# A change to a kernel

A Trainium2 kernel in Tile. Each change is traced through the code before it is run; then its result is given, and at the end why.

## The inputs

From the reference program:

~~~python
D_MODEL = 1024
BATCH = 1
SEQ = 256
DEPTH = 1
CONV_WIDTH = 512
CONV_KERNEL = 31
N_HEADS = 8
QK_NOPE_DIM = 64
QK_ROPE_DIM = 32
V_HEAD_DIM = 64
Q_LORA_RANK = 384
KV_LORA_RANK = 256
ROPE_THETA = 10000.0
Q_BLOCK = 128
QK_HEAD_DIM = QK_NOPE_DIM + QK_ROPE_DIM
MLA_WIDTH = N_HEADS * V_HEAD_DIM
D_FF = 2816
FFN_KERNEL = 3
N_BRANCHES = 2
NORM_EPS = 1e-6
IN_SPLITS = (2 * CONV_WIDTH, Q_LORA_RANK, KV_LORA_RANK, QK_ROPE_DIM, N_BRANCHES * D_MODEL)
D_IN = 2 * CONV_WIDTH + Q_LORA_RANK + KV_LORA_RANK + QK_ROPE_DIM + N_BRANCHES * D_MODEL
DEPTH_2 = 2
CHUNK = 64
RMS_EPS = 1e-6
POOL_WINDOWS = (2, 4, 8, 16)
N_POOL_GROUPS = len(POOL_WINDOWS)
POOL_WIDTH = D_MODEL // 2
POOL_GROUP = POOL_WIDTH // N_POOL_GROUPS
CONV_CH = D_MODEL // 2
CONV_K = 3
MIX_IN0 = POOL_WIDTH + 3 * CONV_CH
HEAD_DIM = 64
N_Q_HEADS = D_MODEL // HEAD_DIM
N_KV_HEADS = 2
Q_PER_KV = N_Q_HEADS // N_KV_HEADS
WINDOW = 128
WINDOW_CHUNKS = -(-WINDOW // CHUNK)
N_BUCKETS = 32
MAX_DISTANCE = 128
def setup_inputs(seed=0):
    out = dict(first_inputs(seed))
    for name, value in second_inputs(seed + 1).items():
        if name != "x":
            out[name + "_2"] = value
    return out
def setup_inputs(seed=0):
    import zlib
    import numpy as np
    out = dict(_drawn_inputs(seed))
    spreads = {}
    factors = {'conv_ln_b': 2.702,
     'q_norm_g': 8.0,
     'kv_norm_g': 3.246,
     'ev_norm_ffn_2': 3.09,
     'od_norm_mix_2': 3.952,
     'od_sinks_2': 64.0,
     'od_b_o_2': 10.242,
     'od_norm_ffn_2': 2.67,
     'final_norm_2': 23.222,
     'od_b_qkv_2': 3.76}
    for name, (base, spread) in spreads.items():
        noise = np.random.default_rng([zlib.crc32(name.encode()), seed]).standard_normal(out[name].shape)
        drawn = base * np.exp(spread * noise) if base else spread * noise
        out[name] = __import__('jax').numpy.asarray(drawn.astype(out[name].dtype))
    for name, factor in factors.items():
        out[name] = (out[name] * factor).astype(out[name].dtype)
    return out
~~~

## The kernel

This version passes the check below. Parts that the changes do not touch are left out, as marked.

~~~python
import math
from collections import deque
from contextlib import ExitStack
import numpy as np
import concourse.bass as bass
import concourse.bacc as bacc
import concourse.tile as tile
from concourse import mybir
from concourse.bass_utils import run_bass_kernel_spmd
F32 = mybir.dt.float32
F32R = mybir.dt.float32r
I32 = mybir.dt.int32
AF = mybir.ActivationFunctionType
ALU = mybir.AluOpType
AX = mybir.AxisListType
PSUM = bass.MemoryType.PSUM
T = 256
D = 1024
KD = 8
FF = 2816
KF = 22
FE = 3584
NE = 8
H1 = 8
EPS = 1e-6
BAND = 384
TWO_PI = 6.283185307179586
C1 = 6.28125
C2 = 0.0019350051879882812
C3 = TWO_PI - C1 - C2
NCAP = 128
EARLY = 0
MANUAL = False
N_MORE = 5
LEAD0 = 8
LEAD1 = 13
N_HALF = 5
AHEAD = 3
NBG = 5
PG = 8
HASTE = 300
CONV_FIRST = 15
BRIEF = {"late_xe", "late_h", "late_ht", "late_o", "hl", "bias", "xqh", "xql", "K", "Q", "gate", "V", "P", "cy", "csq"}
PLAIN = {("conv_in", 0), ("conv_in", 1)} | {("gates", i) for i in range(PG)}
N_MM = 5
N_RAW = 6
N_PAIR = 26
def _tiles(w, cols, k0=0, kn=None):
    kt = w.shape[0] // 128
    kn = kt if kn is None else kn
    v = w.reshape(kt, 128, w.shape[1])[k0:k0 + kn][:, :, cols]
    return np.ascontiguousarray(v.transpose(1, 0, 2)).reshape(128, -1)
def _span(a, n):
    return np.arange(a, a + n)
def _perm_heads():
    return np.concatenate([np.concatenate([_span(64 * i, 64), _span(64 * (8 + i), 64)]) for i in range(8)])
def _dense_chunks():
    out = []
    def full(name, tag, k, starts, n=256):
        for s in starts:
            out.append((name, tag, _span(s, n), 0, k))
    for a in (0, 512, 256, 768):
        full("w_in", "conv_in", 8, [a])
    kr = 1664
    swap = np.concatenate([_span(kr + 16, 16), _span(kr, 16)])
    rope = np.concatenate([_span(kr - 64, 64), _span(kr, 32), swap])
    qkv = np.concatenate([_span(1024, 640), rope])
    for i in range(3):
        out.append(("w_in", "lat", qkv[256 * i:256 * i + 256], 0, 8))
    full("w_in", "gates", 8, [1696 + 256 * i for i in range(EARLY)])
    for half in range(2):
        cols = []
        for h in range(4 * half, 4 * half + 4):
            b = 96 * h
            cols += [_span(b, 96), _span(b + 80, 16), _span(b + 64, 16)]
        out.append(("w_uq", "uq", np.concatenate(cols), 0, 3))
    kn = np.concatenate([_span(128 * h, 64) for h in range(8)])
    vn = kn + 64
    out.append(("w_ukv", "ukv", np.concatenate([kn, vn]), 0, 2))
    full("w_in", "gates", 8, [1696 + 256 * i for i in range(EARLY, 8)])
    full("w_conv_out", "conv_out", 4, [0, 512], 512)
    full("w_mla_out", "mla_out", 4, [0, 512], 512)
    full("w_out", "out1", 8, [0, 256, 512, 768])
    for i in range(11):
        full("w_ffn_up", "ffn1", 8, [256 * i, FF + 256 * i])
    def down(name, tag):
        for c in range(4):
            for k0, kn in ((0, 8), (8, 8), (16, 6)):
                out.append((name, tag, _span(256 * c, 256), k0, kn))
    down("w_ffn_down", "down1")
    full("ev_w_in_2", "ev_in", 8, [0, 256, 1024, 1536, 1280, 1792, 512, 768])
    full("ev_w_out_2", "ev_out", 8, [0, 256, 512, 768])
    for i in range(11):
        full("ev_ffn_gate_2", "ffn2", 8, [256 * i])
        full("ev_ffn_up_2", "ffn2", 8, [256 * i])
    down("ev_ffn_down_2", "down2")
    out.append(("od_w_qkv_2", "kv", _span(1024, 256), 0, 8))
    q = _perm_heads()
    for i in range(4):
        out.append(("od_w_qkv_2", "q", q[256 * i:256 * i + 256], 0, 8))
    full("od_w_o_2", "od_out", 8, [0, 256, 512, 768])
    return out
CHUNKS = _dense_chunks()
SIZES = [len(c[2]) * c[4] for c in CHUNKS]
STARTS = np.concatenate([[0], np.cumsum(SIZES)]).astype(np.int64) * 128
_VECS = [
    ("norm1_g", 8), ("conv_dw_w", 124), ("conv_dw_b", 4), ("conv_ln_g", 4), ("conv_ln_b", 4),
    ("b_conv_out", 8), ("q_norm_g", 3), ("kv_norm_g", 2), ("norm2_g", 8), ("ffn_dw_w", 132),
    ("ffn_dw_b", 44), ("norm_f_g", 8), ("ev_norm_mix_2", 8), ("ev_pool_scale_2", 4),
    ("ev_conv_w_2", 12), ("ev_norm_ffn_2", 8), ("od_norm_mix_2", 8), ("b_q", 8), ("b_kv", 2),
    ("od_b_o_2", 8), ("od_norm_ffn_2", 8), ("od_router_2", 64), ("trig", 3), ("count", 64),
]
POFF = {}
NP = 0
for _n, _c in _VECS:
    POFF[_n] = (NP, _c)
    NP += _c
def _vec(a):
    a = np.asarray(a)
    a = a.reshape(-1, a.shape[-1])
    r, c = a.shape
    return np.ascontiguousarray(a.reshape(r, c // 128, 128).transpose(2, 1, 0)).reshape(128, -1)
def _trig_columns():
    inv = (1.0 / (np.float32(10000.0) ** (np.arange(0, 32, 2, dtype=np.float32) / np.float32(32)))).astype(np.float32)
    p = np.arange(128)
    freq = inv[p % 16]
    turn = np.where(p < 96, 0.25, np.where(p < 112, 0.5, 0.0)).astype(np.float32)
    phase = (turn.astype(np.float64) * TWO_PI).astype(np.float32)
    return np.stack([freq, turn, phase], 1).astype(np.float32)
def _counts():
    t = np.arange(16, dtype=np.float32) + 1
    rows = [np.float32(1.0) / np.minimum(t, np.float32(w)) for w in (2, 4, 8, 16)]
    return np.broadcast_to(np.concatenate(rows).astype(np.float32), (128, 64))
def _buckets():
    nb, ex = 16, 8
    rel = np.arange(BAND) - 255
    n = np.abs(rel)
    nf = np.maximum(n, 1).astype(np.float32)
    large = ex + (np.log(nf / np.float32(ex)) / np.float32(math.log(128 / ex)) * np.float32(nb - ex)).astype(np.int32)
    large = np.minimum(large, nb - 1)
    b = np.where(rel > 0, nb, 0) + np.where(n < ex, n, large)
    return (np.arange(32)[:, None] == b[None, :]).astype(np.float32)
def _at(j, part):
    if part == 4:
        return 6 * j + 8 if j < 6 else 40
    return part + (6 * j - 2 if j else 0)
def _square_consts():
    i = np.eye(128, dtype=np.float32)
    u = np.triu(np.ones((128, 128), np.float32), 1)
    j = np.broadcast_to(np.arange(128, dtype=np.float32), (128, 128))
    return np.concatenate([i, u, j], 1)
def _layout(a):
    g = {n: np.asarray(v) for n, v in a.items()}
    for n, v in g.items():
        if n not in ("x", "positions", "rel_bias_2", "norm_f_g", "final_norm_2"):
            g[n] = v[0]
    wd = np.empty(int(STARTS[-1]), np.float32)
    for (name, _, cols, k0, kn), s, z in zip(CHUNKS, STARTS, SIZES):
        wd[s:s + 128 * z] = _tiles(g[name], cols, k0, kn).reshape(-1)
    o = np.ascontiguousarray(g["od_w_o_2"][_perm_heads()])
    for i, c in enumerate(CHUNKS):
        if c[1] == "od_out":
            wd[STARTS[i]:STARTS[i + 1]] = _tiles(o, c[2]).reshape(-1)
# ... lines 164 to 176 left out
    for n, (s, c) in POFF.items():
        pv[:, s:s + c] = g[n] if n in ("trig", "count") else _vec(g[n])
    return {
        "x_t": np.ascontiguousarray(g["x"][0].reshape(T, 8, 128).transpose(2, 1, 0)).reshape(128, 2048),
# ... lines 181 to 187 left out
class Stream:
    def __init__(self, k, srcs, plain):
        self.k, self.srcs, self.plain, self.wide, self.lead = k, srcs, plain, None, LEAD0
        self.loaded = self.split = self.used = 0
        self.halves = [(i, q) for i, (_, n) in enumerate(srcs) for q in range(1 if i in plain else -(-n // 1024))]
        self.raw, self.parts = {}, {}
    def load(self, upto):
        nc = self.k.nc
        while self.loaded < min(upto, len(self.srcs)):
            i = self.loaded
            ap, n = self.srcs[i]
            more = self.wide is not None and (i - self.wide) % (N_RAW + N_MORE) < N_MORE
            t = (self.k.more if more else self.k.raw).tile([128, 2048], F32, name="raw")
            nc.sync.dma_start(t[:, :n], ap)
            self.raw[i] = t
            self.loaded += 1
    def halve(self):
# ... lines 205 to 213 left out
        hi = self.k.whi.tile([128, 1024], F32R, name="whi")
        lo = self.k.wlo.tile([128, 1024], F32R, name="wlo")
# ... lines 216 to 218 left out
        self.parts.setdefault(i, []).append((hi, lo, n))
    def next(self, kn, held=0):
        i = self.used
        self.load(i + self.lead)
        while self.split < len(self.halves) and (self.halves[self.split][0] <= i or self.ahead(i) < min(AHEAD, N_HALF - 2 - held)):
            self.halve()
        self.used += 1
        cols = self.srcs[i][1] // kn
        out = []
        for hi, lo, n in self.parts.pop(i):
            out += [(hi[:, c:c + cols], lo if lo is None else lo[:, c:c + cols]) for c in range(0, n, cols)]
        return out
    def ahead(self, i):
        return sum(len(v) for j, v in self.parts.items() if j > i)
class Act:
    def __init__(self, tiles):
        self.p = tiles
    def __getitem__(self, i):
        return self.p[i // 2][:, i % 2]
class Body:
    def __init__(self, tc, ctx, aps, dbg=None, stop=None):
        self.tc, self.nc, self.ctx, self.a, self.dbg_aps, self.stop = tc, tc.nc, ctx, aps, dbg or {}, stop
        self.bg = deque()
    def dbg(self, name, act, n=128):
        if name in self.dbg_aps:
            for i, t in enumerate(act.p):
                t = t if t.dtype == F32 else t.bitcast(F32)
                self.nc.gpsimd.dma_start(self.dbg_aps[name][:n, 2 * i:2 * i + 2], t[:n])
    def par(self, name, i=0, n=1):
        s, _ = POFF[name]
        return self.vecs[:, s + i:s + i + n]
    def pair(self, name, dt=F32, shape=(128, 2, 256)):
        return (self.bp if name in BRIEF and self.bp else self.pp).tile(list(shape), dt, name=name, tag="pair")
    def act(self, name, n, dt=F32):
        return Act([self.pair(name, dt) for _ in range(n // 2)])
    def parts(self, name, n=8):
        return self.act(name + "h", n, F32R), self.act(name + "l", n, F32R)
    def row(self, name, shape=(128, 256), dt=F32):
        return self.rp.tile(list(shape), dt, name=name, tag="row")
    def small(self, name, n):
        return self.sm.tile([128, n], F32, name=name, tag=f"s{n}")
    def bank(self, shape=(128, 2, 256), name="mm", bufs=N_MM):
        return self.ps.tile(list(shape), F32, name=name, bufs=bufs)
    def aux(self, shape=(128, 2, 256)):
        return self.bank(shape, "aux", 8 - N_MM)
    def run_bg(self, n=1):
        for _ in range(n):
            while self.bg:
                g = self.bg[0]
                if next(g, "end") == "end":
                    self.bg.popleft()
                    continue
                self.bg.rotate(-1)
                break
    def drain_bg(self):
        while self.bg:
            self.run_bg()
    def mm(self, out, a, b, start, stop):
        self.nc.tensor.matmul(out, a, b, start=start, stop=stop, skip_group_check=True)
    def next(self, kn, held=0):
        self.w = self.st.next(kn, held)
    def mm3(self, ps, kn, nf, x, k0=0, first=True, last=True, c0=0):
        for k, (hi, lo) in enumerate(self.w):
            xh, xl = (None, None) if lo is None else (x[0][k0 + k], x[1][k0 + k])
            for f in range(nf):
                cs = slice(c0 + 128 * f, c0 + 128 * f + 128)
                if lo is None:
                    self.mm(ps[:, f], hi[:, cs], x[2][k0 + k], first and k == 0 and f == 0, last and k == kn - 1)
                    continue
                self.mm(ps[:, f], hi[:, cs], xh, first and k == 0 and f == 0, False)
                self.mm(ps[:, f], hi[:, cs], xl, False, False)
                self.mm(ps[:, f], lo[:, cs], xh, False, last and k == kn - 1)
    def dense(self, x, kn=8, c0=0, new=True, k0=0):
        if new:
            self.next(kn)
        ps = self.bank()
        self.mm3(ps, kn, 2, x, k0, c0=c0)
        return ps
    def halve(self, h, l, src, scale=None):
        nc = self.nc
        if scale is None:
            nc.scalar.activation(h, src, AF.Copy)
            nc.vector.tensor_sub(l, src, h.bitcast(F32))
        else:
            nc.scalar.activation(h, src, AF.Identity, scale=scale)
            nc.vector.scalar_tensor_tensor(l, src, scale, h.bitcast(F32), op0=ALU.mult, op1=ALU.subtract)
    def halve_scaled(self, dst, j, src, name):
        for f in range(2):
            self.halve(dst[0][2 * j + f], dst[1][2 * j + f], src[:, f], self.par(name, 2 * j + f))
    def stat(self):
        return {"acc": self.pair("acc"), "n": 0}
    def stat_add(self, s, v):
        nc = self.nc
        if s["n"] == 0:
            nc.scalar.activation(s["acc"], v, AF.Square)
        else:
            sq = self.pair("sq")
            nc.scalar.activation(sq, v, AF.Square)
            nc.vector.tensor_add(s["acc"], s["acc"], sq)
        s["n"] += 1
    def total(self, tiles):
        ps = self.aux()
        for i, t in enumerate(tiles):
            self.mm(ps[:, 0], self.ones, t, i == 0, i == len(tiles) - 1)
        return ps[:, 0]
    def inv_rms(self, name, ps, n):
        r = self.row(name)
        self.nc.scalar.activation(r, ps, AF.Sqrt, scale=1.0 / n, bias=self.eps)
        self.nc.vector.reciprocal(r, r)
        return r
    def stat_rms(self, name, s, n=D):
        return self.inv_rms(name, self.total([s["acc"][:, 0], s["acc"][:, 1]]), n)
    def both(self, t):
        return t[:, None, :].to_broadcast([128, 2, 256])
    def body(self):
        tc, nc, ctx, a = self.tc, self.nc, self.ctx, self.a
        self.n_raw = N_RAW
        pool = lambda n, b, **kw: ctx.enter_context(tc.tile_pool(name=n, bufs=b, **kw))
        self.cp = pool("cp", 1)
        self.raw, self.whi, self.wlo = pool("rawp", self.n_raw), pool("whip", N_HALF), pool("wlop", N_HALF)
        self.sm, self.rp, self.pp = pool("sm", 8), pool("rp", 8), pool("pp", N_PAIR)
        self.brief = ExitStack()
        self.bp = self.brief.enter_context(tc.tile_pool(name="bp", bufs=4 * N_MORE))
        self.ps = pool("psp", 1, space=PSUM)
        self.dram = pool("dramp", 1, space=bass.MemoryType.DRAM)
        if MANUAL:
            ctx.enter_context(tc.manual_schedule())
        else:
            ctx.enter_context(tc.manual_schedule(engines={mybir.EngineType.SP}))
        wd, we = a["w_dense"], a["w_exp"]
# ... lines 349 to 354 left out
        self.vecs = self.cp.tile([128, NP], F32, name="vecs")
# ... lines 356 to 358 left out
        self.sq = self.cp.tile([128, 384], F32, name="squares")
        nc.gpsimd.dma_start(self.sq, a["squares"])
        self.ident, self.upper, self.iota = (self.sq[:, 128 * i:128 * i + 128] for i in range(3))
        self.ones = self.cp.tile([128, 128], F32, name="ones")
        nc.vector.memset(self.ones, 1.0)
        self.eps = self.cp.tile([128, 1], F32, name="eps")
        nc.vector.memset(self.eps, EPS)
        self.st.load(3)
        self.identr = self.cp.tile([128, 128], F32R, name="identr")
# ... lines 368 to 389 left out
    def trig(self):
        nc = self.nc
        pi = self.row("posi", dt=I32)
        nc.gpsimd.dma_start(pi, self.a["pos"].partition_broadcast(128).rearrange("p a t -> p (a t)"))
        self.tg = self.row("trig")
        ang, n = self.tg, self.row("turns")
        nc.vector.tensor_copy(n, pi)
        nc.vector.tensor_scalar(ang, n, self.par("trig", 0), None, op0=ALU.mult)
# ... lines 398 to 405 left out
    def block1(self):
        nc = self.nc
        u = self.cp.tile([128, 4, 286], F32, name="wide")
# ... lines 409 to 411 left out
        for i in range(2):
            x = self.xn if i else self.xg
            val, gate, z = self.dense(x), self.dense(x), self.pair("z")
            y = u[:, 2 * i:2 * i + 2, 15:271]
            if i == 0:
                nc.vector.tensor_mul(y, val, self.both(self.rstd))
                nc.vector.tensor_mul(z, gate, self.both(self.rstd))
                val, gate = y, z
            nc.scalar.activation(z, gate, AF.Sigmoid)
            nc.vector.tensor_mul(y, val, z)
        lat = self.act("lat", 6)
        kr, t = self.pair("kr"), self.pair("krt")
        for i in range(3):
            p = self.dense(self.xn)
            if i < 2:
                nc.scalar.activation(lat.p[i], p, AF.Copy)
            else:
                nc.scalar.activation(lat[4], p[:, 0], AF.Copy)
                nc.vector.tensor_mul(t[64:96, 0], p[64:96, 1], self.tg[64:96])
                nc.vector.tensor_mul(t[64:96, 1], p[96:, 1], self.tg[96:])
            self.run_bg(2)
        self.K, self.Q = self.act("K", 8), self.act("Q", 8)
# ... lines 434 to 437 left out
        for name, a, b, n in (("q", 0, 3, 384), ("kv", 3, 5, 256)):
# ... lines 439 to 442 left out
            for k in range(a, b):
                nc.vector.scalar_tensor_tensor(lat[k], lat[k], self.par(name + "_norm_g", k - a), r,
                                               op0=ALU.mult, op1=ALU.mult)
                self.halve(lp[0][k], lp[1][k], lat[k])
        gates = self.act("gate", 16)
        self.gate_i = 0
        def gate():
            p = self.dense(self.xn)
            nc.scalar.activation(gates.p[self.gate_i], p, AF.Copy)
            self.gate_i += 1
            self.run_bg(NBG)
        for _ in range(EARLY):
            gate()
        cb = self.both(self.tg)
        for half in range(2):
# ... lines 458 to 472 left out
        V = []
        for b in range(2):
            p = self.bank((128, 512))
            ts = slice(128 * b, 128 * b + 128)
            for k in range(2):
# ... lines 478 to 481 left out
                self.mm(p, kh, lo, False, k == 1)
            V.append(self.pair("V", shape=(128, 512)))
            nc.scalar.activation(V[b], p, AF.Copy)
        self.dbg("Q", self.Q, 96)
# ... lines 486 to 488 left out
        for _ in range(CONV_FIRST):
            next(conv)
        self.bg.append(conv)
        self.bg.append(self.mla(V, o))
        for _ in range(EARLY, 8):
            gate()
        self.drain_bg()
        self.dbg("ch", self.conv[0])
# ... lines 497 to 514 left out
        self.dbg("x1", self.x)
    def project(self, y, gname, bias=None):
        s, xn = self.stat(), self.parts("xn")
        for j in range(4):
            self.residual(j, self.dense(y), s, xn, gname, bias)
        self.rstd, self.xn = self.stat_rms("rstd", s), xn
    def residual(self, j, ps, s, xn, gname, bias=None):
        nc = self.nc
        x = self.x.p[j]
        if bias is None:
            nc.vector.tensor_add(x, ps, x)
        else:
            for f in range(2):
                nc.vector.scalar_tensor_tensor(x[:, f], ps[:, f], self.par(bias, 2 * j + f), x[:, f],
                                               op0=ALU.add, op1=ALU.add)
        self.stat_add(s, x)
        if xn is not None:
            self.halve_scaled(xn, j, x, gname)
    def conv31(self, u):
        nc = self.nc
        y = self.act("cy", 4)
        n = 0
        for c in range(4):
            w = lambda j: self.par("conv_dw_w", 31 * c + j)
            nc.vector.tensor_scalar(y[c], u[:, c, 0:256], w(0), self.par("conv_dw_b", c), op0=ALU.mult, op1=ALU.add)
            for j in range(1, 31):
                nc.vector.scalar_tensor_tensor(y[c], u[:, c, j:j + 256], w(j), y[c], op0=ALU.mult, op1=ALU.add)
                n += 1
                if n % 4 == 0:
                    yield
        mu = self.row("mu")
        nc.scalar.activation(mu, self.total([y[c] for c in range(4)]), AF.Copy, scale=1.0 / 512)
        yield
        for p in y.p:
            nc.vector.tensor_sub(p, p, self.both(mu))
        sq = self.act("csq", 4)
        for p, q in zip(y.p, sq.p):
            nc.scalar.activation(q, p, AF.Square)
# ... lines 553 to 558 left out
        for c in range(4):
            nc.scalar.activation(y[c], y[c], AF.Silu, scale=self.par("conv_ln_g", c), bias=self.par("conv_ln_b", c))
        yield
        for i in range(2):
            self.halve(self.conv[0].p[i], self.conv[1].p[i], y.p[i])
    def mla(self, V, o):
        nc = self.nc
        scale = 96.0 ** -0.5
        P, PT = {}, {}
        po = None
        def scores(h):
# ... lines 570 to 576 left out
            for q in range(2):
                self.last_exp = nc.scalar.activation(p[:, q], ps[:, q], AF.Exp, bias=mx[:, q:q + 1], scale=scale,
                                                     accum_out=mx[:, 2 + q:3 + q])
            nc.vector.reciprocal(mx[:, 2:], mx[:, 2:])
# ... lines 581 to 583 left out
        def turn(h):
            ps = self.aux()
            for k in range(2):
                for q in range(2):
                    nc.tensor.transpose(ps[:, k, 128 * q:128 * q + 128], P[h][:, q, 128 * k:128 * k + 128], self.ident)
            t = self.pair("PT")
            nc.scalar.activation(t, ps, AF.Copy)
            PT[h] = t
# ... lines 592 to 608 left out
    def ffn_mul(self, g, u):
        h, l = self.pair("hh", F32R), self.pair("hl", F32R)
        self.nc.vector.tensor_mul(g, g, u)
        self.halve(h, l, g)
        self.hid[0].p.append(h)
        self.hid[1].p.append(l)
    def down(self, done):
        for j in range(4):
            ps = self.bank()
            for k0, kn in ((0, 8), (8, 8), (16, 6)):
                self.next(kn)
                self.mm3(ps, kn, 2, self.hid, k0, k0 == 0, k0 == 16)
            done(j, ps)
    def ffn1(self):
# ... lines 623 to 625 left out
        for i in range(11):
            ys = []
            for part in range(2):
# ... lines 629 to 631 left out
                for f in range(2):
                    t = 22 * part + 2 * i + f
                    w = lambda j: self.par("ffn_dw_w", 3 * t + j)
                    nc.scalar.activation(y[:, f], z[:, f], AF.Identity, scale=w(1), bias=self.par("ffn_dw_b", t))
                    nc.vector.scalar_tensor_tensor(y[:, f, 1:], z[:, f, :255], w(0), y[:, f, 1:],
                                                   op0=ALU.mult, op1=ALU.add)
# ... lines 638 to 645 left out
        def done(j, ps):
            self.residual(j, ps, s, None, None)
            for f in (2 * j, 2 * j + 1):
                nc.scalar.activation(x2[f], self.x[f], AF.Identity, scale=self.par("norm_f_g", f))
            self.halve_scaled(xn, j, x2.p[j], "ev_norm_mix_2")
            self.stat_add(s2, x2.p[j])
        self.down(done)
        r1 = self.stat_rms("rf", s)
        t = self.row("ms")
        nc.vector.tensor_mul(t, self.total([s2["acc"][:, 0], s2["acc"][:, 1]]), r1)
        nc.vector.tensor_mul(t, t, r1)
# ... lines 657 to 662 left out
    def even(self):
        nc = self.nc
        rb = self.both(self.rstd)
        pw = self.pair("poolw", shape=(128, 4, 128))
        nc.gpsimd.dma_start(pw, self.a["pool_w"].rearrange("p (g c) -> p g c", g=4))
        u = self.wide
        nc.gpsimd.memset(u[:, :, :16], 0.0)
        ping = [self.cp.tile([128, 272], F32, name=f"ping{i}") for i in range(2)]
# ... lines 671 to 676 left out
        def pool():
            for g in range(4):
                ug = u[:, g, :272]
                for n in range(g + 1):
                    src, d = (ping[(n + 1) % 2] if n else ug), ping[n % 2]
                    nc.vector.tensor_add(d[:, 16:], src[:, 16:], src[:, 16 - (1 << n):272 - (1 << n)])
                yield
                t = self.row("pl")
                nc.vector.scalar_tensor_tensor(t, d[:, 16:], 0.5 ** (g + 1), ug[:, 16:],
                                               op0=ALU.mult, op1=ALU.subtract)
# ... lines 687 to 734 left out
    def bias_table(self):
        nc = self.nc
        oh, rb = self.pair("buckets", shape=(32, BAND)), self.row("relb", (32, 16))
        nc.gpsimd.dma_start(oh, self.a["buckets"])
        nc.gpsimd.dma_start(rb, self.a["rel_bias"])
        ps = self.aux((128, BAND))
        self.mm(ps[:16], rb, oh, True, True)
        t = self.pair("band", shape=(16, BAND))
        nc.scalar.activation(t, ps[:16], AF.Copy)
        self.skew = self.dram.tile([16, 128 * BAND], F32, name="skew")
        nc.gpsimd.dma_start(self.skew.rearrange("h (q r) -> h q r", q=128),
                            t[:, None, :].to_broadcast([16, 128, BAND]))
    def bias_load(self):
        nc = self.nc
        self.bias = Act([self.pair("bias") for _ in range(8)])
        for i, t in enumerate(self.bias.p):
            src = bass.AP(tensor=self.skew.tensor, offset=self.skew.offset + 2 * i * 128 * BAND + 127,
                          ap=[[BAND - 1, 128], [128 * BAND, 2], [1, 256]])
            nc.gpsimd.dma_start(t, src)
            nc.gpsimd.memset(t[:64, :, 192:], -1e30)
            nc.gpsimd.memset(t[64:, :, :64], -1e30)
    def odd(self):
# ... lines 757 to 759 left out
        nc.gpsimd.dma_start(self.sinks, self.a["sinks"].partition_broadcast(128).rearrange("p a t -> p (a t)"))
        gw = self.pair("gw", shape=(128, 8, 8))
        nc.vector.tensor_mul(gw, self.par("od_router_2", 0, 64).rearrange("p (k e) -> p k e", e=NE),
                             self.par("od_norm_ffn_2", 0, 8)[:, :, None].to_broadcast([128, 8, 8]))
        kv, z = self.pair("kv"), self.pair("z")
        nc.vector.tensor_mul(z, self.dense(self.xn), rb)
        for f in range(2):
            nc.scalar.activation(kv[:, f], z[:, f], AF.Identity, bias=self.par("b_kv", f))
        ps = self.aux((128, 2, 128))
        for b in range(2):
            nc.tensor.transpose(ps[:, b], kv[:, 1, 128 * b:128 * b + 128], self.ident)
        V = self.row("V2", (128, 2, 128))
# ... lines 772 to 774 left out
        self.Q = Act([])
        live = []
        def step():
            for g in live[::-1]:
                if next(g, "end") == "end":
                    live.remove(g)
        for j in range(4):
            p, z, q = self.dense(self.xn), self.pair("z"), self.pair("q")
            nc.vector.tensor_mul(z, p, rb)
            for f in range(2):
                nc.scalar.activation(q[:, f], z[:, f], AF.Identity, bias=self.par("b_q", 2 * j + f))
            self.Q.p.append(q)
            for i in (2 * j, 2 * j + 1):
# ... lines 788 to 794 left out
        self.more = self.brief.enter_context(self.tc.tile_pool(name="more", bufs=N_MORE, reuse_waits="tile"))
        self.st.wide, self.st.lead = self.st.loaded, LEAD1
        s = self.stat()
        self.x0 = [[self.pair("x0", shape=(128, 512)) for _ in range(2)] for _ in range(2)]
        self.xt = [[self.pair("xt", shape=(128, 512)) for _ in range(2)] for _ in range(2)]
        self.low = self.small("low", 8)
        nc.vector.tensor_scalar(self.low, self.iota[:, :NE], -8.0, None, op0=ALU.add)
        lg = self.aux((128, 2, 8))
        self.ex = {}
        for j in range(4):
            ps = self.dense(o)
            with self.tc.high_priority(offset=HASTE):
# ... lines 807 to 822 left out
                if j == 3:
                    place()
                    S = self.slots(0)
# ... lines 826 to 831 left out
    def attend(self, i, kv, V, o):
        nc = self.nc
        s1, s0 = self.pair("s1"), self.row("s0", (128, 2, 128))
        for g in range(2):
            h, r = 8 * g + i, slice(64 * g, 64 * g + 64)
            ps = self.aux((128, BAND))
            self.mm(ps[:, :256], self.Q[i][r, 128:], kv[r, 0], True, True)
            self.mm(ps[:, 256:], self.Q[i][r, :128], kv[r, 0, :128], True, True)
            nc.vector.scalar_tensor_tensor(s1[:, g], ps[:, :256], 0.125, self.bias[h], op0=ALU.mult, op1=ALU.add)
            nc.vector.scalar_tensor_tensor(s0[:, g], ps[:, 256:], 0.125, self.bias[h][:, 128:], op0=ALU.mult, op1=ALU.add)
        m = self.small("m", 16)
        mx, nm, sm, se = (m[:, 4 * n:4 * n + 4].rearrange("p (b g) -> p b g", b=2) for n in range(4))
# ... lines 844 to 849 left out
        for b, s in ((0, s0), (1, s1)):
            for g in range(2):
                nc.scalar.activation(s[:, g], s[:, g], AF.Exp, bias=nm[:, b, g:g + 1], accum_out=sm[:, b, g:g + 1])
        nc.scalar.activation(se, se, AF.Exp)
        nc.vector.tensor_add(sm, sm, se)
# ... lines 855 to 860 left out
        for g in range(2):
            ps = self.aux((128, BAND))
            for n, t in enumerate((s0[:, g], s1[:, g, :128], s1[:, g, 128:])):
                nc.tensor.transpose(ps[:, 128 * n:128 * n + 128], t, self.ident)
            pt.append(self.pair("pt", shape=(128, BAND)))
            nc.scalar.activation(pt[g], ps, AF.Copy)
        yield
        ps = self.aux((128, 256))
        for g in range(2):
            r = slice(64 * g, 64 * g + 64)
            self.mm(ps[r], V[:, 0, r], pt[g][:, :256], True, False)
            self.mm(ps[r, 128:], V[:, 1, r], pt[g][:, 256:], False, True)
        self.halve(o[0][i], o[1][i], ps)
    def rank(self, lg):
        nc = self.nc
        sm = lambda n: self.cp.tile([128, 2, NE], F32, name=n)
        l, c, sel = sm("l"), sm("c"), sm("sel")
        oh1, oh2 = self.oh = sm("oh1"), sm("oh2")
        m = self.tops = self.cp.tile([128, 5, 2], F32, name="tops")
        up = lambda t: t[:, :, None].to_broadcast([128, 2, NE])
        io = self.iota[:, None, :NE].to_broadcast([128, 2, NE])
        low = self.low[:, None, :].to_broadcast([128, 2, NE])
        nc.vector.tensor_copy(l, lg)
        def top(oh, mx, at):
            nc.vector.tensor_reduce(mx, l, axis=AX.X, op=ALU.max)
            nc.vector.tensor_tensor(c, l, up(mx), op=ALU.is_equal)
            nc.vector.scalar_tensor_tensor(c, c, -8.0, io, op0=ALU.mult, op1=ALU.add)
            nc.vector.tensor_reduce(at, c, axis=AX.X, op=ALU.min)
            nc.vector.tensor_tensor(oh, low, up(at), op=ALU.is_equal)
        top(oh1, m[:, 0], m[:, 2])
        nc.vector.scalar_tensor_tensor(l, oh1, -3e38, l, op0=ALU.mult, op1=ALU.add)
        top(oh2, m[:, 1], m[:, 2])
        nc.vector.tensor_add(sel, oh1, oh2)
        pc = self.aux((128, 3, NE))
        self.mm(pc[:, 0], self.upper, sel[:, 0], True, True)
        self.mm(pc[:, 1], self.upper, sel[:, 1], True, False)
        self.mm(pc[:, 1], self.ones, sel[:, 0], False, True)
        self.place = sm("place")
        def place():
            nc.vector.scalar_tensor_tensor(self.place, pc[:, :2], 1.0, sel, op0=ALU.add, op1=ALU.mult)
            nc.vector.tensor_scalar(self.place, self.place, -1.0, None, op0=ALU.add)
            self.sel = sel
        return place
    def weigh(self, s):
        nc = self.nc
        oh1, oh2 = self.oh
        m = self.tops
        up = lambda t: t[:, :, None].to_broadcast([128, 2, NE])
        ps = self.aux((128, 2, 2))
        for b in range(2):
            for f in range(2):
                self.mm(ps[:, b], s["acc"][:, f, 128 * b:128 * b + 128], self.ones[:, :2], f == 0, f == 1)
        rs = self.small("rs", 2)
        nc.scalar.activation(rs, ps[:, :, 0], AF.Sqrt, scale=1.0 / D, bias=self.eps)
        nc.vector.reciprocal(rs, rs)
        w1, w2 = m[:, 3], m[:, 4]
        nc.vector.tensor_sub(m[:, 2], m[:, 1], m[:, 0])
        nc.vector.tensor_mul(m[:, 2], m[:, 2], rs)
        nc.scalar.activation(w2, m[:, 2], AF.Exp)
        nc.vector.tensor_scalar(w1, w2, 1.0, None, op0=ALU.add)
        nc.vector.reciprocal(w1, w1)
        nc.vector.tensor_mul(w2, w2, w1)
        self.scal = self.cp.tile([128, 2, NE, 2], F32, name="scal")
        nc.vector.tensor_copy(self.scal[:, :, :, 1], up(rs))
        nc.vector.tensor_mul(oh1, oh1, up(w1))
        nc.vector.tensor_mul(oh2, oh2, up(w2))
        nc.vector.tensor_add(self.scal[:, :, :, 0], oh1, oh2)
    def slots(self, e):
        S = self.row("S", (128, 2, NCAP))
        for b in range(2):
            self.nc.vector.tensor_scalar(S[:, b], self.iota, self.place[:, b, e:e + 1], None, op0=ALU.is_equal)
        return S
    def weights(self, e, S, xe):
        nc = self.nc
        S_t = self.row("St", (128, T), F32R)
        ps = self.aux((128, 258))
        for b in range(2):
            self.mm(ps[:, 256:], S[:, b], self.scal[:, b, e], b == 0, b == 1)
        for b in range(2):
            nc.tensor.transpose(ps[:, 128 * b:128 * b + 128], S[:, b], self.ident)
        cs = self.small("cs", 2)
        nc.vector.tensor_copy(cs, ps[:, 256:])
        nc.scalar.activation(S_t, ps[:, :256], AF.Copy)
        self.ex[e] = {"St": S_t, "cw": cs[:, 0:1], "rs": cs[:, 1:2], "x": xe}
    def feats(self, e, S):
        xe = [[self.pair("xe" + n, F32R, (128, 4, NCAP)) for _ in range(2)] for n in "hl"]
        for i in range(4):
            ps = self.aux((128, 2, NCAP))
            h, ks = i // 2, (2 * i % 4, 2 * i % 4 + 1)
            for k in ks:
                for b in range(2):
                    self.mm(ps[:, k % 2], self.x0[b][h][:, 128 * k:128 * k + 128], S[:, b], b == 0, b == 1)
            for k in ks:
                self.halve(xe[0][h][:, k], xe[1][h][:, k], ps[:, k % 2], self.par("od_norm_ffn_2", 4 * h + k))
        return xe
    def gather(self, e):
        S = self.slots(e)
        yield
        xe = self.feats(e, S)
        yield
        self.weights(e, S, xe)
    def wide_mm(self, ps, x):
        for h in range(2):
            self.next(4)
            for k, (hi, lo) in enumerate(self.w):
                xh, xl = x[0][h][:, k], x[1][h][:, k]
                self.mm(ps, xh, hi, h + k == 0, False)
                self.mm(ps, xl, hi, False, False)
                self.mm(ps, xh, lo, False, h + k == 4)
    def expert(self, e, before):
        nc = self.nc
        x = self.ex[e]
        out = [self.bank((128, 512)) for _ in range(2)]
        def turn(h):
            ps = self.aux((128, 4, NCAP))
            for k in range(4):
                nc.tensor.transpose(ps[:, k], h[:, 128 * k:128 * k + 128], self.ident)
            t = [self.pair("ht" + n, F32R, (128, 4, NCAP)) for n in "hl"]
            self.halve(t[0], t[1], ps)
            return t
        def down(j, t):
            ws = []
            for n in range(2):
                self.next(2, 2 * n if j == 6 else 0)
                ws += self.w
                if j < 6:
                    for c in range(2):
                        half(j, t, ws, c, (2 * n, 2 * n + 1))
            if j == 6:
                for c in range(2):
                    half(j, t, ws, c, range(4))
        def half(j, t, ws, c, fs):
            cs = slice(512 * c, 512 * c + 512)
            for f in fs:
                hh, hl, (hi, lo) = t[0][:, f], t[1][:, f], ws[f]
                self.mm(out[c], hh, hi[:, cs], j + f == 0, False)
                self.mm(out[c], hl, hi[:, cs], False, False)
                self.mm(out[c], hh, lo[:, cs], False, j == 6 and f == 3)
        h = None
        for j in range(8):
            if j < 7:
                g = self.bank((128, 512))
                self.wide_mm(g, x["x"])
            if j == 0:
                before()
            if h is not None:
                t = turn(h)
            if j < 7:
                u = self.bank((128, 512))
                self.wide_mm(u, x["x"])
                h = self.pair("h", shape=(128, 512))
                nc.scalar.activation(h, g, AF.Silu, scale=x["rs"])
                nc.vector.scalar_tensor_tensor(h, u, x["rs"], h, op0=ALU.mult, op1=ALU.mult)
            if j:
                down(j - 1, t)
            self.run_bg()
        o = []
        for c in range(2):
            o.append([self.pair("o" + n, F32R, (128, 512)) for n in "hl"])
            self.halve(o[c][0], o[c][1], out[c], x["cw"])
        return x["St"], o, e == 0
    def scatter(self, S_t, o, first, after=lambda b, c: None):
        for c in range(2):
            for b in range(2):
                ps = self.aux((128, 512))
                st = S_t[:, 128 * b:128 * b + 128]
                self.mm(ps, st, o[c][0], True, False)
                self.mm(ps, st, o[c][1], False, True)
                self.nc.vector.tensor_add(self.xt[b][c], ps, (self.x0 if first else self.xt)[b][c])
                after(b, c)
    def count(self):
        nc = self.nc
        pc = self.aux((128, NE))
        for b in range(2):
            self.mm(pc, self.ones, self.sel[:, b], b == 0, b == 1)
        most, top = self.small("most", 1), self.cp.tile([128, 1], I32, name="topi")
        nc.vector.tensor_reduce(most, pc, axis=AX.X, op=ALU.max)
        nc.vector.tensor_copy(top, most)
        self.late = self.cp.tile([128, 2, NE], F32, name="late")
        nc.vector.tensor_scalar(self.late, self.place, -float(NCAP), None, op0=ALU.add)
        self.most = nc.values_load(top[0:1, 0:1], min_val=0, max_val=T,
                                   skip_runtime_bounds_check_because="a count of tokens")
    def overflow(self):
        self.brief.close()
        self.bp = self.ctx.enter_context(self.tc.tile_pool(name="late", bufs=4 * N_MORE, reuse_waits="tile"))
        with self.tc.If(self.most > NCAP):
            last = None
            for e in range(NE):
                last = self.late_expert(e, last)
    def late_expert(self, e, last):
        nc = self.nc
        we = self.a["w_exp"]
        def chunk(i, k):
            t = self.raw.tile([128, 2048], F32, name="raw")
            nc.sync.dma_start(t, we[e, i])
            return t.rearrange("p (k c) -> p k c", k=k)
        S, S_t = self.row("S", (128, 2, NCAP)), self.row("St", (128, T))
        with self.tc.issue_after(last.ins) if last else ExitStack():
            for b in range(2):
                nc.vector.tensor_scalar(S[:, b], self.iota, self.late[:, b, e:e + 1], None, op0=ALU.is_equal)
        ps = self.aux((128, 258))
        for b in range(2):
            nc.tensor.transpose(ps[:, 128 * b:128 * b + 128], S[:, b], self.ident)
        for b in range(2):
            self.mm(ps[:, 256:], S[:, b], self.scal[:, b, e], b == 0, b == 1)
        nc.scalar.activation(S_t, ps[:, :256], AF.Copy)
        cs = self.small("cs", 2)
        nc.vector.tensor_copy(cs, ps[:, 256:])
        xe = []
        for h in range(2):
            ps = self.aux((128, 4, NCAP))
            xe.append(self.pair("late_xe", shape=(128, 4, NCAP)))
            for k in range(4):
                for b in range(2):
                    self.mm(ps[:, k], self.x0[b][h][:, 128 * k:128 * k + 128], S[:, b], b == 0, b == 1)
                nc.scalar.activation(xe[h][:, k], ps[:, k], AF.Identity, scale=self.par("od_norm_ffn_2", 4 * h + k))
        out = [self.bank((128, 512)) for _ in range(2)]
        for j in range(7):
            gu = []
            for part in range(2):
                ps = self.bank((128, 512))
                for h in range(2):
                    w = chunk(_at(j, 2 * part) + h, 4)
                    for k in range(4):
                        self.mm(ps, xe[h][:, k], w[:, k], h + k == 0, h + k == 4)
                gu.append(ps)
            t = self.pair("late_h", shape=(128, 512))
            nc.scalar.activation(t, gu[0], AF.Silu, scale=cs[:, 1:2])
            nc.vector.scalar_tensor_tensor(t, gu[1], cs[:, 1:2], t, op0=ALU.mult, op1=ALU.mult)
            ps = self.aux((128, 4, NCAP))
            for k in range(4):
                nc.tensor.transpose(ps[:, k], t[:, 128 * k:128 * k + 128], self.ident)
            ht = self.pair("late_ht", shape=(128, 4, NCAP))
            nc.scalar.activation(ht, ps, AF.Copy)
            for f in range(4):
                if f % 2 == 0:
                    w = chunk(_at(j, 4) + f // 2, 2)
                for c in range(2):
                    self.mm(out[c], ht[:, f], w[:, f % 2, 512 * c:512 * c + 512], j + f == 0, j + f == 9)
        for c in range(2):
            o = self.pair("late_o", shape=(128, 512))
            nc.scalar.activation(o, out[c], AF.Copy, scale=cs[:, 0:1])
            for b in range(2):
                py = self.aux((128, 512))
                self.mm(py, S_t[:, 128 * b:128 * b + 128], o, True, True)
                last = nc.vector.tensor_add(self.xt[b][c], py, self.xt[b][c])
        return last
    def moe(self):
        nc = self.nc
        last = None
        for e in range(NE):
            if e + 1 < NE:
                self.bg.append(self.gather(e + 1))
            if e == 1:
                self.count()
            last_out = last
            last = self.expert(e, lambda: last_out and self.scatter(*last_out))
            self.drain_bg()
        fin = [self.pair("final", shape=(128, 512)) for _ in range(2)]
        for c in range(2):
            nc.gpsimd.dma_start(fin[c], self.a["final"][:, 512 * c:512 * c + 512].partition_broadcast(128)
                                .rearrange("p a t -> p (a t)"))
        ss, y = self.small("ss", 4), {}
        def after(b, c):
            sq = self.pair("sq", shape=(128, 512))
            nc.scalar.activation(sq, self.xt[b][c], AF.Square, accum_out=ss[:, 2 * b + c:2 * b + c + 1])
            y[b, c] = self.pair("y", shape=(128, 512))
            nc.vector.tensor_mul(y[b, c], self.xt[b][c], fin[c])
        self.scatter(*last)
        self.overflow()
        for b in range(2):
            for c in range(2): after(b,c)
        r = self.small("r", 2)
        v = ss.rearrange("p (b c) -> p b c", c=2)
        nc.vector.tensor_add(r, v[:, :, 0], v[:, :, 1])
        nc.scalar.activation(r, r, AF.Sqrt, scale=1.0 / D, bias=self.eps)
        nc.vector.reciprocal(r, r)
        for b in range(2):
            for c in range(2):
                t = y[b, c]
                if c:
                    nc.scalar.activation(t, t, AF.Copy, scale=r[:, b:b + 1])
                else:
                    nc.vector.tensor_scalar(t, t, r[:, b:b + 1], None, op0=ALU.mult)
                (nc.scalar if c else nc.sync).dma_start(
                    self.a["out"][0, 128 * b:128 * b + 128, 512 * c:512 * c + 512], t)
def _program(tc, aps, dbg=None, stop=None):
    with ExitStack() as ctx:
        Body(tc, ctx, aps, dbg, stop).body()
def kernel(**inputs):
    arrays = _layout(inputs)
    nc = bacc.Bacc("TRN2", target_bir_lowering=False, num_devices=1)
    aps = {n: nc.dram_tensor(n, v.shape, mybir.dt.from_np(v.dtype), kind="ExternalInput").ap()
           for n, v in arrays.items()}
    aps["out"] = nc.dram_tensor("out", (1, T, D), F32, kind="ExternalOutput").ap()
    with tile.TileContext(nc) as tc:
        _program(tc, aps)
    r = run_bass_kernel_spmd(nc, [arrays], core_ids=[0])
    return r.results[0]["out"]
~~~

## The check

Each version is built for the chip and then run in the instruction-level simulator with its race detector on. The run must end, and the outputs must be finite and agree with the reference within bounds. A version can fail by a data race, a semaphore race, a deadlock, NaN or inf, wrong values, a read of memory that it has not written, or a refusal by the build. The simulator fills memory that was never written with NaN and refuses most reads of bytes that still belong to an earlier tile. Tile gives a tile its slot at its first write; tiles of one tag take their slots in the order in which the code first writes them, while other ready work may be reordered; a deadlock over slots is found when the kernel is built. The race detector takes semaphore waits and drains, with what follows from them, as order. Queue order serves between TensorE's matmuls and transposes, except in the row-tile case below; on another engine it does not order a compute instruction's write after an earlier compute instruction's read, whatever the distance. It also counts as data races, when nothing orders them, two engines on one PSUM bank and 32-partition quadrant, reads included; two matmuls from different row tiles of one tiling mode into one bank and quadrant; and two Pool instructions in which different Q7 cores both read or both write the same 16 partitions, the cores being counted from each operand's start partition. A wait on an engine's compute instruction covers its earlier compute instructions. Most reads of SBUF or PSUM bytes last written under another tensor's name are refused, padding included.

## Change 1, to the kernel above

~~~diff
--- before.py
+++ after.py
@@ -40,7 +40,7 @@
 PG = 8
 HASTE = 300
 CONV_FIRST = 15
-BRIEF = {"late_xe", "late_h", "late_ht", "late_o", "hl", "bias", "xqh", "xql", "K", "Q", "gate", "V", "P", "cy", "csq"}
+BRIEF = {"late_S", "late_St", "late_xe", "late_h", "late_ht", "late_o", "hl", "bias", "xqh", "xql", "K", "Q", "gate", "V", "P", "cy", "csq"}
 PLAIN = {("conv_in", 0), ("conv_in", 1)} | {("gates", i) for i in range(PG)}
 N_MM = 5
 N_RAW = 6
@@ -981,12 +981,12 @@
         def down(j, t):
             ws = []
             for n in range(2):
-                self.next(2, 2 * n if j == 6 else 0)
+                self.next(2, 2 * n if j + e == 13 else 0)
                 ws += self.w
-                if j < 6:
+                if j + e < 13:
                     for c in range(2):
                         half(j, t, ws, c, (2 * n, 2 * n + 1))
-            if j == 6:
+            if j + e == 13:
                 for c in range(2):
                     half(j, t, ws, c, range(4))
         def half(j, t, ws, c, fs):
@@ -1054,7 +1054,7 @@
             t = self.raw.tile([128, 2048], F32, name="raw")
             nc.sync.dma_start(t, we[e, i])
             return t.rearrange("p (k c) -> p k c", k=k)
-        S, S_t = self.row("S", (128, 2, NCAP)), self.row("St", (128, T))
+        S, S_t = self.pair("late_S", shape=(128, 2, NCAP)), self.pair("late_St", shape=(128, T))
         with self.tc.issue_after(last.ins) if last else ExitStack():
             for b in range(2):
                 nc.vector.tensor_scalar(S[:, b], self.iota, self.late[:, b, e:e + 1], None, op0=ALU.is_equal)
@@ -1120,16 +1120,14 @@
         for c in range(2):
             nc.gpsimd.dma_start(fin[c], self.a["final"][:, 512 * c:512 * c + 512].partition_broadcast(128)
                                 .rearrange("p a t -> p (a t)"))
+        self.overflow()
         ss, y = self.small("ss", 4), {}
         def after(b, c):
             sq = self.pair("sq", shape=(128, 512))
             nc.scalar.activation(sq, self.xt[b][c], AF.Square, accum_out=ss[:, 2 * b + c:2 * b + c + 1])
             y[b, c] = self.pair("y", shape=(128, 512))
             nc.vector.tensor_mul(y[b, c], self.xt[b][c], fin[c])
-        self.scatter(*last)
-        self.overflow()
-        for b in range(2):
-            for c in range(2): after(b,c)
+        self.scatter(*last, after)
         r = self.small("r", 2)
         v = ss.rearrange("p (b c) -> p b c", c=2)
         nc.vector.tensor_add(r, v[:, :, 0], v[:, :, 1])
~~~

### Trace

1. The hunks, in order.
- Hunk 1: `BRIEF` gains "late_S" and "late_St", so `pair` sends these names to `self.bp`, tag "pair".
- Hunk 2: in `down`, `j == 6` becomes `j + e == 13` and `j < 6` becomes `j + e < 13`. It touches the matmul order into banks `out[0]`, `out[1]` (tag "mm"), and `held` in `Stream.next` (pools `whip`, `wlop`, 5 slots each).
- Hunk 3: `S`, `S_t` of `late_expert` move from pool `rp` (tag "row", 8 slots) to pool "late" (tag "pair", `4 * N_MORE` = 20 slots), shapes (128, 2, 128) and (128, 256).
- Hunk 4: `self.overflow()` moves ahead of the last scatter, and `after` becomes the callback of `self.scatter(*last, after)`. It touches `xt[b][c]`, `St` and `o` of expert 7, `ss`, `y`, `sq`, tag "aux", and the closing of `self.brief`.

2. Hunk 2, loops. `j` in `down` runs 0..6 and `e` runs 0..7, so `j + e == 13` holds only at e = 7, j = 6. That case keeps the old path. For e = 0..6, j = 6 now takes the path of j < 6. At n = 0, `self.next(2, 0)` makes `ws` two entries long and `half` reads `fs = (0, 1)`. At n = 1, `ws` has four entries and `half` reads `(2, 3)`. Every `ws[f]` exists when read, and each f reaches each c once.

3. Flags. Start is `j + f == 0`: only j = 0, f = 0, once per bank, unchanged. Stop is `j == 6 and f == 3`, which under the new order is still the last matmul into each `out[c]` (n = 1, f = 3, the `lo` product). `out[0]` and `out[1]` are separate (128, 512) fp32 tiles, a bank each, so interleaving c clears no foreign written-bits. Per bank the order f = 0, 1, 2, 3 is kept, so the sums are the same.

4. Does `held = 0` at n = 1 starve `whip`? A chunk of 2048 columns gives two halves. At n = 1 the current chunk holds 2 slots and look-ahead is `min(3, 5 - 2 - 0)` = 3, total 5 of 5. The halves of n = 0 are read by matmuls traced before the n = 1 call, so their release needs nothing later. At e = 7, j = 6 four halves stay live and `held = 2` limits look-ahead to 1, so at most 5 again. No cycle forms.

5. Hunks 1 and 3, routing. `overflow` sets `self.bp` to pool "late" before `late_expert` runs, so both names land there. Each needs 1024 B per partition against a slot of 2048 B, the size of `late_xe` (4 × 128 × 4 B); the pool does not grow. `S[:, b]` is written for b = 0, 1 by `tensor_scalar` before the transposes. `S_t` is written whole by `activation(S_t, ps[:, :256], AF.Copy)` before the closing matmul. Both stay F32, the dtype of `o`, `ident` and `x0` beside them.

6. Slots of "late". One late expert allocates S, St, 2 `late_xe`, 7 × (`late_h`, `late_ht`) and 2 `late_o`: 20 tiles. Long-lived are St and the two `late_xe`; S dies after the `xe` matmuls; h and ht die within their j. Here, with 20 slots for the 20 tiles of one expert, a wait for a slot is a wait on readers traced earlier. Even under strict rotation, tile number 20 is S of the next expert, which `issue_after(last.ins)` places behind the previous expert's last add. No deadlock here.

7. Hunk 4, tiles that now live across the `If`. `St` of expert 7 holds 1 of 8 "row" slots, and the block no longer allocates from `rp`. The four `o` tiles ("oh", "ol") are not in `BRIEF`, so they sit in `pp`: with 4 `x0`, 4 `xt` and 2 `fin` the printed count is 14 of 26, and the block takes nothing from `pp`. `out` of expert 7 is read by `self.halve(o[c][0], o[c][1], out[c], x["cw"])` before the block, which frees its "mm" slots; the block needs 4 of 5 (`out` twice, `gu` twice). `cw` ("s2") is last read there too. Nothing the block waits for is released only after it.

8. Closing `self.brief` earlier. Pool "more" is in it, and every `raw` tile from it has been split by the end of `expert(7)`, which precedes `overflow` in both versions. The last scatter reads `St` (`rp`), `o` and `xt` (`pp`), none in a closed pool. The lines of `odd` that close the first `bp` are left out.

9. Values of `xt`. Who writes `xt` before the block reads it? The scatter of expert 0, called through `before()` in `expert(1)` with `first` true, writes all four tiles from `x0`. At the block `xt` holds experts 0..6. The block adds the late parts in place; the last scatter has `first` = (7 == 0), false, so it reads `self.xt` and adds expert 7. Only the order of fp32 additions changes. `x0` is read, never written, in the block.

10. `after` as callback. `after(b, c)` follows the single `tensor_add` to `xt[b][c]` in that scatter, which is now the final write of that tile. The order is (0,0), (1,0), (0,1), (1,1), writing `ss` columns `2 * b + c` = 0, 2, 1, 3. All four precede `tensor_add(r, v[:, :, 0], v[:, :, 1])`. `ss` (tag "s4") is first written after the block, as before. `fin[c]` is loaded by DMA before the block and read after it, also as before.

11. Neighbours on the engines. On VectorE the sequence is `tensor_add` into `xt[b][c]`, then `tensor_mul(y, xt, fin)` directly behind it. The Trainium skill, "VectorE: DVE Perf Modes", warns that a same-engine read after a write needs a semaphore. The code runs outside `tile_critical`, so the framework draws that wait from the tile's access history. ScalarE's Square reads SBUF only, so ScalarE does not meet the "aux" bank. `tensor_add` has one PSUM input.

12. Slots after the block. The scatter adds 4 `y` and up to 4 `sq` to the 14 of step 7: at most 22 of 26 printed. Older `pp` tiles such as `self.x` have their last readers in left-out lines ahead of `moe`. "aux" has 3 slots for 4 tiles; the fourth waits on the first `tensor_add`, which depends on nothing later.

13. Order across the block. The block is scheduled as a unit. Its in-place adds depend on the scatter of expert 6, and the last scatter depends on them, through the same `xt` tiles. When `most > 128` is false the block is skipped and `xt` is already complete up to expert 6. The earlier version had the same kinds of edge into and out of the block; the new ones are `St` and `o`, written before it and read after it under their own names, in slots that step 7 shows untouched.

14. Weighing. No certain fault was found. The riskiest new access is the read of expert 7's `St` after the block: had the block kept rotating tag "row" through 16 tiles, that slot would have been contested. The line `self.pair("late_S", ...), self.pair("late_St", ...)` closes it by moving both to "late". The remaining risk is a build-time slot cycle from lines left out. The forecast is a pass.

Verdict before the run: it passes the check (chance of passing: 88 in 100).

### Result

The version passed the check.

## Why change 1 passed

A near version deadlocked:

~~~text
DeadlockException: Deadlock detected!
Tile S_17020 (needed by I-17019, BassTileConditionalBlock from kernel.py::1046) is waiting for a slot of tag 'row' of pool 'rp' (bufs=8); only 1 of that tag's slots is held (by St_15345), but this control-flow block can't start until as many are free as its body uses.
If the tiles on a line above must be live at the same time, raise bufs= for their tag or give some of them another tag.
  line 1154, in kernel: with tile.TileContext(nc) as tc:
~~~

From that version to this one:

~~~diff
--- before.py
+++ after.py
@@ -41,5 +41,5 @@
 HASTE = 300
 CONV_FIRST = 15
-BRIEF = {"late_xe", "late_h", "late_ht", "late_o", "hl", "bias", "xqh", "xql", "K", "Q", "gate", "V", "P", "cy", "csq"}
+BRIEF = {"late_S", "late_St", "late_xe", "late_h", "late_ht", "late_o", "hl", "bias", "xqh", "xql", "K", "Q", "gate", "V", "P", "cy", "csq"}
 PLAIN = {("conv_in", 0), ("conv_in", 1)} | {("gates", i) for i in range(PG)}
 N_MM = 5
@@ -1055,5 +1055,5 @@
             nc.sync.dma_start(t, we[e, i])
             return t.rearrange("p (k c) -> p k c", k=k)
-        S, S_t = self.row("S", (128, 2, NCAP)), self.row("St", (128, T))
+        S, S_t = self.pair("late_S", shape=(128, 2, NCAP)), self.pair("late_St", shape=(128, T))
         with self.tc.issue_after(last.ins) if last else ExitStack():
             for b in range(2):
~~~

The weak place is the entry of `with self.tc.If(self.most > NCAP):`, which now comes before the last scatter. The deciding rule comes from the message: the block cannot start until as many slots of a tag are free as its body uses.

In the near version `late_expert` took `S` and `S_t` from `self.row`. That is 2 × 8 = 16 tiles through tag 'row', which has 8 slots. St_15345, likely expert 7's `S_t` from `weights`, held one slot, and 7 free were too few. Its last readers are the matmuls of the final scatter. Their `ps` tiles are of tag "aux", whose tiles take their slots in the order in which the code first writes them, so these matmuls come behind the block, which writes "aux" tiles of its own; the adds into `xt` follow the block too. So S_17020 waited for ever.

The same `self.row` line stood in the kernel before the change. There `self.scatter(*last)` ran before `self.overflow()` and released the slot.

`self.pair("late_S", ...), self.pair("late_St", ...)` takes the block off `rp`. The two new `BRIEF` names send the tiles to pool "late", which `overflow` opens empty. Without those names they would go to `pp`, where 14 printed tiles leave at most 12 of 26 slots for 16 tiles; that would likely deadlock too (not run).

No run shows whether the block's body executed.

On a chip. No chip run of this version is shown, and a pass in the simulator leaves that open.

The trace in hindsight. Steps 7 and 14 decided it: expert 7's `St` lives across the block, which no longer allocates from `rp`. Step 14 called the slot "contested" without having the entry rule that the message states.

Step 7's "the block needs 4 of 5" is false as an entry condition. Four is the live count. The body allocates 2 + 14 = 16 "mm" tiles per expert, so by the message's rule it likely needs all 5. This was harmless, since no printed "mm" tile outlives `expert(7)`.

Steps 8 and 12 rested on left-out lines, for the first `bp` and the older `pp` tiles. The pass settles those doubts and step 14's slot cycle, for the build and the simulator.

To carry over. When a change moves a `tc.If` block ahead of a tile's last reader, list every pool tag that the body allocates from and check whether a tile of that tag is written before the block and read after it. Compare the free slots with the slots that the whole body uses, not with its peak live count.
